# A change to a kernel

A Trainium2 kernel in raw Bass. Each change is traced through the code before it is run; then its result is given, and at the end why.

## The inputs

From the reference program:

~~~python
D_MODEL = 1024
BATCH = 1
SEQ = 128
DEPTH = 4
DEC_BATCH = 1
DEC_SEQ = 128
PAST_LEN = 128
GRID_W = 64
N_MIXERS = 3
N_POOL_LAYERS = (DEPTH + 2) // 3
N_ATTN_LAYERS = (DEPTH + 1) // 3
N_FOURIER_LAYERS = DEPTH // 3
POOL_WINDOWS = (2, 4, 8, 16)
POOL_GROUPS = 4
POOL_CH = D_MODEL // POOL_GROUPS
HEAD_DIM = 64
N_HEADS = D_MODEL // HEAD_DIM
WIN_ROWS = 8
WIN_COLS = 16
FOURIER_GROUPS = 4
N_EXPERTS = 16
N_EXPERT_GROUPS = 4
EXPERTS_PER_GROUP = N_EXPERTS // N_EXPERT_GROUPS
TOP_K = 2
D_EXPERT = 512
EPS = 1e-6
ATTN_SCALE = HEAD_DIM ** -0.5
kernel_name = 'hybrid_pool_natten_fourier_moe_dit_step'
_drawn_inputs = setup_inputs
def setup_inputs(seed: int = 0) -> dict:
    key = jax.random.key(seed)
    kk = jax.random.split(key, 24)
    D = D_MODEL
    def nrm(k, shape, s):
        return jax.random.normal(k, shape, jnp.float32) * s
    return {
        'x_prompt': nrm(kk[0], (BATCH, SEQ, D), 1.0),
        'x_sample': nrm(kk[1], (DEC_BATCH, DEC_SEQ, D), 1.0),
        'cache_k': nrm(kk[2], (DEC_BATCH, N_ATTN_LAYERS, PAST_LEN, N_HEADS, HEAD_DIM), 1.0),
        'cache_v': nrm(kk[3], (DEC_BATCH, N_ATTN_LAYERS, PAST_LEN, N_HEADS, HEAD_DIM), 1.0),
        'c': nrm(kk[4], (DEC_BATCH, D), 1.0),
        'c_ctx': nrm(kk[5], (D,), 1.0),
        'ada_w': nrm(kk[6], (DEPTH, D, 6 * D), 0.5 * D ** -0.5),
        'ada_b': nrm(kk[7], (DEPTH, 6 * D), 0.01),
        'norm1_g': 1.0 + nrm(kk[8], (DEPTH, D), 0.1),
        'norm2_g': 1.0 + nrm(kk[9], (DEPTH, D), 0.1),
        'pool_w': nrm(kk[10], (N_POOL_LAYERS, POOL_GROUPS, POOL_CH, POOL_CH), POOL_CH ** -0.5),
        'pool_scale': 1.0 + nrm(kk[11], (N_POOL_LAYERS, D), 0.1),
        'attn_wqkv': nrm(kk[12], (N_ATTN_LAYERS, D, 3 * D), D ** -0.5),
        'attn_wo': nrm(kk[13], (N_ATTN_LAYERS, D, D), D ** -0.5),
        'attn_rpb': nrm(kk[14], (N_ATTN_LAYERS, N_HEADS, 2 * WIN_ROWS - 1, 2 * WIN_COLS - 1), 0.1),
        'fourier_w': nrm(kk[15], (N_FOURIER_LAYERS, D, D), D ** -0.5),
        'router_w': nrm(kk[16], (D, N_EXPERTS), D ** -0.5),
        'router_b': nrm(kk[17], (N_EXPERTS,), 0.01),
        'moe_w_gate': nrm(kk[18], (DEPTH, N_EXPERTS, D, D_EXPERT), D ** -0.5),
        'moe_w_up': nrm(kk[19], (DEPTH, N_EXPERTS, D, D_EXPERT), D ** -0.5),
        'moe_w_down': nrm(kk[20], (DEPTH, N_EXPERTS, D_EXPERT, D), D_EXPERT ** -0.5),
        'final_norm_g': 1.0 + nrm(kk[21], (D,), 0.1),
    }
def setup_inputs(seed=0):
    import zlib
    import numpy as np
    out = dict(_drawn_inputs(seed))
    spreads = {}
    factors = {}
    for name, (base, spread) in spreads.items():
        noise = np.random.default_rng([zlib.crc32(name.encode()), seed]).standard_normal(out[name].shape)
        drawn = base * np.exp(spread * noise) if base else spread * noise
        out[name] = __import__('jax').numpy.asarray(drawn.astype(out[name].dtype))
    for name, factor in factors.items():
        out[name] = (out[name] * factor).astype(out[name].dtype)
    return out
~~~

## The kernel

This version passes the check below. Parts that the changes do not touch are left out, as marked.

~~~python
from contextlib import ExitStack
import numpy as np
import concourse.bass as bass
from concourse import mybir
F32 = mybir.dt.float32
F32R = mybir.dt.float32r
I32 = mybir.dt.int32
ALU = mybir.AluOpType
ACT = mybir.ActivationFunctionType
AX_X = mybir.AxisListType.X
P = 128
D = 1024
DB = D // P
SEQ = 128
NSEQ = 2
T = NSEQ * SEQ
DEPTH = 4
HEADS = 16
HD = 64
# ... lines 20 to 22 left out
NG = E // GROUP
F = 512
FB = F // P
SLOTS = 64
# ... lines 27 to 32 left out
KINDS = [l % 3 for l in range(DEPTH)]
HALF = D // 2
RING = 12
UNIT = 2048
THIRDS = 3
ADA_UNITS = DB
def ada_units(t):
    return [("ada", t, b) for b in range(ADA_UNITS)]
def matrix_units(name, c):
# ... lines 42 to 53 stand in the diff
    for kind, h in ([("gate", 0), ("up", 0), ("gate", 1), ("up", 1)] if block == "gu" else [("dn", 0), ("dn", 1)])
]
NU = len(GROUP_UNITS)
AT_IN_GROUP = {u: i for i, u in enumerate(GROUP_UNITS)}
LAYER_UNITS = NG * NU
UNIT_AT, EXPERTS_AT, FIRST_OF_LAYER = {}, [], []
_n = 0
for _l in range(DEPTH):
# ... lines 62 to 64 left out
        _n += 1
    EXPERTS_AT.append(_n)
# ... lines 67 to 78 stand in the diff
VALS = NSEQ * NG + NSEQ
def host_constants():
    i = np.arange(P)
    base = np.zeros((P, C_END), np.float32)
# ... lines 83 to 122 left out
def build(nc, x_prompt, x_sample, cache_k, cache_v, c, c_ctx, ada_w, ada_b, norm1_g, norm2_g, pool_w,
# ... lines 124 to 127 left out
    with ctx:
        def sb(name, shape, dt=F32, stack=ctx):
            return stack.enter_context(nc.sbuf_tensor(name, shape, dt))
        def sem(name):
            return ctx.enter_context(nc.semaphore(name))
        x = sb("x", [P, NSEQ, D])
        ring = sb("ring", [P, RING, UNIT])
        const = sb("const", [P, C_END])
        mods = sb("mods", [P, DEPTH, 6 * DB, NSEQ])
        amul = sb("amul", [P, DEPTH, 2, DB, NSEQ])
# ... lines 138 to 141 left out
        gb = sb("gb", [P, NSEQ, D])
        y = gb[:, 0, :].rearrange("p (s d) -> p s d", s=NSEQ)
        g2x = sb("g2x", [P, NSEQ, HALF])
        grow = sb("grow", [P, 2, 512])
# ... lines 146 to 169 left out
        ident = const[:, C_IDENT:C_IDENT + P]
# ... lines 171 to 174 left out
        before = const[:, C_BEFORE:C_BEFORE + 16]
# ... lines 176 to 179 left out
            hT = sb("hT", [P, DB, T], F32, moe)
            xh = sb("xh", [P, NSEQ, D], F32, moe)
# ... lines 182 to 193 left out
        with ExitStack() as at:
            sb("at_hT", [P, DB, T], F32, at)
            soft = sb("soft", [P, 2, 2, 3 * P], F32, at)
            pT = sb("pT", [P, 2, 2, 3 * P], F32, at)
            qT = sb("qT", [P, DB, T], F32, at)
            kT = sb("kT", [P, DB, T], F32, at)
            vtok = sb("vtok", [P, NSEQ, D], F32, at)
            ckT = sb("ckT", [P, DB, SEQ], F32, at)
            bias = sb("bias", [P, HEADS, P], F32, at)
            ck = sb("ck", [P, D], F32, at)
            cv = sb("cv", [P, D], F32, at)
# ... lines 205 to 209 left out
        with ExitStack() as pl:
            sb("pl_hT", [P, DB, T], F32, pl)
            sb("pl_xh", [P, NSEQ, D], F32, pl)
            ztok = sb("ztok", [P, 4, NSEQ, 256], F32, pl)
            sb("pl_experts", [P, 8 * D], F32, pl)
            kpool = sb("kpool", [P, 4, P], F32, pl)
            vrow = sb("vrow", [P, P], F32, pl)
            rpad = sb("rpad", [HEADS, 3, P], F32, pl)
# ... lines 218 to 224 stand in the diff
        part_sums = xh[:, 0, 0:T]
        oT, knew = hT, ck
        gain = hT[:, 0:4, :].rearrange("p b t -> p (b t)")
        ps = ctx.enter_context(nc.psum_tensor("ps", [P, 8, 512], F32))
# ... lines 229 to 243 left out
        s_mod = sem("s_mod")
        s_grow = sem("s_grow")
        s_bc1 = sem("s_bc1")
        s_gb = sem("s_gb")
        s_bc2 = sem("s_bc2")
        s_g2x = sem("s_g2x")
# ... lines 250 to 253 left out
        s_xha = sem("s_xha")
        s_xhd = sem("s_xhd")
        s_hp = sem("s_hp")
        s_ha = sem("s_ha")
        s_hd = sem("s_hd")
# ... lines 259 to 279 left out
        s_o = sem("s_o")
# ... lines 281 to 286 stand in the diff
        s_out0 = sem("s_out0")
# ... lines 288 to 321 left out
        CLOSES = [1, 3, 5, 7, 17, 19]
# ... lines 323 to 328 stand in the diff
        @block.sync
# ... lines 330 to 436 left out
        def _(ac):
# ... lines 438 to 451 left out
            def normed_rows(n, src):
# ... lines 453 to 457 left out
                for r in range(2):
                    nc.scalar.activation(xh[:, 0, r * HALF:(r + 1) * HALF], src[r], ACT.Copy, scale=rs[:, 0:1]).then_inc(s_xha, 1)
# ... lines 460 to 467 left out
            def new_rows():
                for r in range(2):
                    nc.scalar.activation(X_ROWS[r], SUMS[r], ACT.Copy).then_inc(s_xa, 1)
# ... lines 471 to 493 stand in the diff
                    ac.wait_ge(s_z, 3 * j + g + 1)
                    nc.scalar.activation(ztok[:, g, :, :].rearrange("p s n -> p (s n)"), ps[:, B_ACC + g, :],
                                         ACT.Copy).then_inc(s_za, 1)
# ... lines 497 to 501 left out
            def projected(l):
                for i in range(4):
                    ac.wait_ge(s_xr, XR_BEFORE[l] + i + 1)
                    cc, s = i // 2, i % 2
                    square(x[:, s, cc * HALF:(cc + 1) * HALF], s, cc, cc * HALF, HALF)
            def attention(l, base):
                def empty(i, dst, src):
                    nc.scalar.activation(dst, src, ACT.Copy).then_inc(s_ja, 1)
                def part(i):
                    return ps[:, job_bank(i), :].rearrange("p (d t) -> p d t", d=2)
                for i in (0, 2):
                    ac.wait_ge(s_job, JOB_DONE[i])
                    empty(i, qT[:, 2 * i:2 * i + 2, :], part(i))
# ... lines 515 to 521 stand in the diff
                for n in range(2):
                    ac.wait_ge(s_job, JOB_DONE[K_TURNS + n])
                    empty(K_TURNS + n, knew[:, n * 512:(n + 1) * 512], ps[:, job_bank(K_TURNS + n), :])
# ... lines 525 to 531 stand in the diff
                        for half, (a, b) in enumerate(((0, P), (P, 3 * P))):
# ... lines 533 to 536 left out
                def copy_turned(hp):
# ... lines 538 to 540 left out
                    nc.scalar.activation(pT[:, hp % 2, :, :], ps[:, 0:2, 0:3 * P], ACT.Copy).then_inc(s_pts, 1)
# ... lines 542 to 544 left out
                for hp in range(PAIRS):
                    if hp + 1 < PAIRS:
# ... lines 547 to 564 stand in the diff
                    ac.wait_ge(s_kv, 32)
                nc.scalar.preload_act_table(ACT.Sigmoid)
                def high(i):
                    ac.wait_ge(s_tok, 4 * l + i + 1)
                    m = (i % 2) * 64
                    nc.scalar.activation(h_hi[:, i // 2, :].rearrange("p (b m) -> p b m", b=DB)[:, :, m:m + 64],
                                         ps[:, TOKEN_BANKS[i], :].rearrange("p (m b) -> p b m", b=DB), ACT.Copy).then_inc(s_thi, 1)
# ... lines 572 to 614 left out
            for l in range(DEPTH):
# ... lines 616 to 619 left out
                    normed_rows(0, X_ROWS)
# ... lines 621 to 627 stand in the diff
                    mixer_pool(l)
                elif KINDS[l] == 1:
                    attention(l, base)
                else:
# ... lines 632 to 639 stand in the diff
                n = ac.value_load(rounds[0:1, l:l + 1], min_val=1, max_val=MAX_ROUNDS)
# ... lines 641 to 647 left out
        def _(v):
            links = [0]
            def link(ins):
                links[0] += 1
                ins.then_inc(s_link, 1)
# ... lines 653 to 673 left out
            def normed_rows():
                for r in range(2):
                    v.tensor_scalar(xh[:, 1, r * HALF:(r + 1) * HALF], X_ROWS[r], rs[:, 1:2], None, ALU.mult).then_inc(s_xhd, 1)
            def new_rows(l, base):
# ... lines 678 to 681 left out
                link(v.scalar_tensor_tensor(xh[:, 1, HALF:D], X_ROWS[1], 1.0, X_ROWS[1], ALU.mult, ALU.mult,
                                            accum_out=ssq[:, 1, 1:2]))
# ... lines 684 to 694 stand in the diff
            def ada_rows(t, l, base):
                v.wait_ge(s_used, used(UNIT_AT[("ada", t, ADA_UNITS - 1)], l, base))
                v.wait_ge(s_adab[t % 2], 64 * (t // 2 + 1))
                v.tensor_tensor(rows[:, :], ps[:, B_ADA, :], adabr[:, t % 2, :], ALU.add).then_inc(s_rows, 1)
                of, cc = t // THIRDS, t % THIRDS
                if cc > 0:
                    v.wait_ge(s_rows, t + 1)
                half = slice(0, 64) if cc == 1 else slice(64, 128)
                if cc == 1 and KINDS[of] == 0:
                    v.wait_ge(s_psr, 32 * (of // 3 + 1))
                    v.tensor_tensor(grow[half, of % 2, :], rows[half, :], psr[half, :], ALU.mult).then_inc(s_grow, 1)
                elif cc > 0:
                    v.tensor_copy(grow[half, of % 2, :], rows[half, :]).then_inc(s_grow, 1)
            def ada_mods(t):
                of, cc = t // THIRDS, t % THIRDS
                v.wait_ge(s_adat, t + 1)
                ins = v.tensor_copy(mods[:, of, cc * 16:(cc + 1) * 16, :].rearrange("p (j m) s -> p j m s", j=4),
                                    ps[:, B_ADA, :].rearrange("p (m j r) -> p j m r", m=4, j=4)[:, :, :, 0:NSEQ])
                if cc == 1:
                    ins.then_inc(s_mod, 1)
                else:
                    link(ins)
                    which = cc // 2
                    gain = vecs[:, 16 + which * 32 + of * DB:16 + which * 32 + (of + 1) * DB]
                    v.scalar_tensor_tensor(amul[:, of, which, :, :], mods[:, of, (1 + 3 * which) * DB:(2 + 3 * which) * DB, :], 1.0,
                                           gain.unsqueeze(2).to_broadcast([P, DB, NSEQ]), ALU.add, ALU.mult).then_inc(s_mod, 1)
            def add_piece(bank_piece, gate, piece):
                link(v.tensor_tensor(gate, bank_piece, gate, ALU.mult))
                v.tensor_tensor(piece, piece, gate, ALU.add).then_inc(s_xr, 1)
            def mixer_pool(l):
                j = l // 3
                v.wait_ge(s_z, 3 * j + 2)
                v.tensor_copy(ztok[:, 1, :, :].rearrange("p s n -> p (s n)"), ps[:, B_ACC + 1, :]).then_inc(s_zd, 1)
                v.wait_ge(s_used, used(UNIT_AT[("pool", j, 0)], l, bases[l]))
                v.tensor_copy(ztok[:, 3, :, :].rearrange("p s n -> p (s n)"), ps[:, B_ACC + 3, :]).then_inc(s_zd, 1)
            def pool_added(l):
                j = l // 3
                v.wait_ge(s_gb, 4 * (l + 1))
# ... lines 733 to 746 stand in the diff
                base = bases[l]
                def closed(i, dst, src, cc):
                    v.wait_ge(s_used, used(UNIT_AT[("qkv", cc, 1)], l, base))
# ... lines 750 to 760 stand in the diff
                for b in range(4):
# ... lines 762 to 771 stand in the diff
                    if hp >= 2:
                        v.wait_ge(s_pt2, hp - 1)
                    banks = ps[:, 4 + 2 * par:6 + 2 * par, 0:3 * P]
# ... lines 775 to 780 left out
                    v.tensor_scalar(mstat[:, par, 1, :], mstat[:, par, 0, :], -1.0, None, ALU.mult).then_inc(s_max, 1)
                def normalise(hp):
# ... lines 783 to 785 left out
                    for half, (a, b) in enumerate(((0, P), (P, 3 * P))):
                        r = mstat[:, par, 0, half:4:2].unsqueeze(2).to_broadcast([P, 2, b - a])
                        ins = v.tensor_tensor(soft[:, par, :, a:b], soft[:, par, :, a:b], r, ALU.mult)
                    ins.then_inc(s_prob, 1)
                def copy_output(hp):
                    v.wait_ge(s_o, hp + 1)
                    v.tensor_copy(oT[:, hp, :], ps[:, 2, 0:T]).then_inc(s_os, 1)
# ... lines 793 to 795 left out
                for hp in range(PAIRS):
# ... lines 797 to 799 left out
                        copy_output(hp - 1)
# ... lines 801 to 815 stand in the diff
            def low(l, i):
# ... lines 817 to 822 left out
            def router(l):
                v.wait_ge(s_part, l + 1)
                v.tensor_copy(part_sums, ps[:, B_PART, 0:T]).then_inc(s_sums, 1)
# ... lines 826 to 831 left out
                at = 0
                for i in range(3):
                    m = 3 - i
                    ins = v.tensor_tensor(r_pair[:, :, at:at + m], sel[:, :, i:i + 1].to_broadcast([P, NSEQ * NG, m]),
# ... lines 836 to 864 left out
            def after_first_places(l):
# ... lines 866 to 869 left out
                for s in range(NSEQ):
                    ins = v.tensor_scalar(gx[:, :, s, :], r_w[:, s, :].rearrange("p (g e) -> p g e", g=NG),
                                          r_den[:, s:s + 1], None, ALU.mult)
                ins.then_inc(s_gx, 1)
            def rounds_of(l):
# ... lines 875 to 881 left out
                v.tensor_scalar(rounds[:, l:l + 1], r_cnt[:, 4:5], 1.0, None, ALU.add).then_inc(s_rounds, 1)
                v.wait_ge(s_rounds, l + 1)
            bases = [0]
            for l in range(DEPTH):
                base = bases[l]
                if l == 0:
                    norm_chain(0)
                    normed_rows()
                    ada_rows(0, 0, 0)
                    ada_mods(0)
                else:
# ... lines 893 to 907 stand in the diff
                    fourier(l)
                norm_chain(2 * l + 1)
                normed_rows()
# ... lines 911 to 921 stand in the diff
                def onehots(group, count):
# ... lines 923 to 982 left out
            for s in range(NSEQ):
                for r in range(2):
                    cols = slice(r * HALF, (r + 1) * HALF)
                    src = ps[:, B_ACC + r, :] if s == 0 else x[:, s, cols]
                    v.scalar_tensor_tensor(x[:, s, cols], src, rs[:, s:s + 1], gain[:, cols],
                                           ALU.mult, ALU.mult).then_inc(s_yo, 1)
        @block.tensor
        def _(pe):
# ... lines 991 to 993 left out
            def ada(t, a, b, l, base):
                if a == 0 and t > 0:
                    pe.wait_ge(s_mod, t)
                for i in range(a, b):
                    w = unit(UNIT_AT[("ada", t, i)], l, base)
                    for j in range(4):
# ... lines 1000 to 1005 stand in the diff
                    mm = pe.transpose(ps[:, B_ADA, m * P:(m + 1) * P], rows[:, m * P:(m + 1) * P], ident)
                mm.then_inc(s_adat, 1)
            def normed(n):
                for j in range(4):
# ... lines 1010 to 1040 stand in the diff
                sums_out(l)
                w = unit(UNIT_AT[("pool", j, 0)], l, base).rearrange("p (g b d) -> p g b d", g=4, b=2)
# ... lines 1043 to 1048 left out
            def pool_tokens(l):
                j = l // 3
                pe.wait_ge(s_kc, 16 if j == 0 else 48)
                for g in range(4):
                    if g % 2 == 0:
# ... lines 1054 to 1066 stand in the diff
                                mm = pe.matmul(ps[:, banks[2 * cc + s], :], src[:, 4 * h + b, s * SEQ:(s + 1) * SEQ],
# ... lines 1068 to 1072 left out
            def attention(l, base):
# ... lines 1074 to 1082 left out
                def by_channel(i, cc):
                    w = [unit(UNIT_AT[("qkv", cc, h)], l, base) for h in range(2)]
                    for n in range(2):
                        room(i + n)
                        for d in range(2):
                            for b in range(DB):
                                at = (b % 4) * 512 + (2 * n + d) * P
# ... lines 1090 to 1095 left out
                def by_token(i, cc):
                    w = [unit(UNIT_AT[("qkv", cc, h)], l, base) for h in range(2)]
                    for s in range(NSEQ):
                        room(i + s)
                        for b in range(DB):
                            at = (b % 4) * 512
# ... lines 1102 to 1105 left out
                        else:
# ... lines 1107 to 1119 stand in the diff
                for b in range(4):
                    room(FLIPS + b)
                    pe.matmul(ps[:, job_bank(FLIPS + b), :], kattn[:, 1, :], flat[:, b * 512:(b + 1) * 512],
# ... lines 1123 to 1130 left out
                for n in range(2):
                    room(K_TURNS + n)
# ... lines 1133 to 1160 stand in the diff
                        for i in range(3):
                            mm = pe.transpose(ps[:, e, i * P:(i + 1) * P], soft[:, hp % 2, e, i * P:(i + 1) * P], ident)
                    mm.then_inc(s_pt2, 1)
                def attend(hp):
# ... lines 1165 to 1177 stand in the diff
                for hp in range(PAIRS):
                    turn(hp)
# ... lines 1180 to 1222 stand in the diff
            def router(l, base):
                whole_h(2 * l + 1)
# ... lines 1225 to 1261 left out
                if l == 0:
                    ada(3, 4, ADA_UNITS, l, base)
                    ada_turn(3)
                    pe.wait_ge(s_mod, 4)
                pe.wait_ge(s_tlo, 4 * l + 4)
            pe.wait_ge(s_vec_in, 16 * N_VECTOR_LOADS)
            pe.transpose(ps[:, 0, 0:80], vrow[0:80, :], ident[0:80, 0:80]).then_inc(s_vt, 1)
            pe.wait_ge(s_cact, 1)
            base = 0
            for l in range(DEPTH):
                if l == 0:
# ... lines 1273 to 1301 stand in the diff
                    ada_turn(10)
                router(l, base)
                def group(it, g, first):
# ... lines 1305 to 1307 left out
                    at = EXPERTS_AT[l]
# ... lines 1309 to 1416 left out
                n = pe.value_load(rounds[0:1, l:l + 1], min_val=1, max_val=MAX_ROUNDS)
# ... lines 1418 to 1424 stand in the diff
_OUTS = [((1, 128, 1024), "float32"), ((1, 128, 1024), "float32"),
# ... lines 1426 to 1444 left out
~~~

## The check

Each version is built for the chip and then run in the instruction-level simulator with its race detector on. The run must end, and the outputs must be finite and agree with the reference within bounds. A version can fail by a data race, a semaphore race, a deadlock, NaN or inf, wrong values, a read of memory that it has not written, or a refusal by the build. The simulator fills memory that was never written with NaN and refuses most reads of bytes that still belong to an earlier tile. The race detector takes semaphore waits and drains, with what follows from them, as order. Queue order serves between TensorE's matmuls and transposes, except in the row-tile case below; on another engine it does not order a compute instruction's write after an earlier compute instruction's read, whatever the distance. It also counts as data races, when nothing orders them, two engines on one PSUM bank and 32-partition quadrant, reads included; two matmuls from different row tiles of one tiling mode into one bank and quadrant; and two Pool instructions in which different Q7 cores both read or both write the same 16 partitions, the cores being counted from each operand's start partition. A wait on an engine's compute instruction covers its earlier compute instructions. Most reads of SBUF or PSUM bytes last written under another tensor's name are refused, padding included.

## Change 1, to the kernel above

~~~diff
--- before.py
+++ after.py
@@ -42,12 +42,13 @@
     return [(name, c, h) for h in range(2)]
 BEFORE_EXPERTS = [
     ada_units(0) + [("pool", 0, 0)] + ada_units(1) + ada_units(2) + ada_units(3),
-    matrix_units("qkv", 0) + ada_units(4)[:4] + matrix_units("qkv", 1) + ada_units(4)[4:] + matrix_units("qkv", 2)
-    + matrix_units("qkv", 3) + ada_units(5) + matrix_units("qkv", 4) + matrix_units("qkv", 5)
-    + ada_units(6) + ada_units(7) + ada_units(8) + matrix_units("wo", 0) + matrix_units("wo", 1),
+    ada_units(4) + [u for c in range(6) for u in matrix_units("qkv", c)]
+    + ada_units(5) + ada_units(6) + ada_units(7) + ada_units(8)[:4]
+    + matrix_units("wo", 0) + matrix_units("wo", 1) + ada_units(8)[4:],
     ada_units(9) + matrix_units("four", 0) + ada_units(10)[:4] + matrix_units("four", 1) + ada_units(10)[4:],
-    [("pool", 1, 0)] + ada_units(11),
+    ada_units(11) + [("pool", 1, 0)],
 ]
+FILLS = {1: (4, [0, 2, 6, 8]), 2: (9, [0, 2, 5, 5]), 3: (11, [0, 2, 6, 8])}
 GROUP_UNITS = [
     (kind, e, h)
     for block, e in (("gu", 0), ("gu", 1), ("dn", 0), ("gu", 2), ("dn", 1), ("gu", 3), ("dn", 2), ("dn", 3))
@@ -67,12 +68,14 @@
     _n += LAYER_UNITS
 B_GU, B_T, B_Y, B_G, B_ACC = 0, 1, 2, 3, 4
 B_ADA = B_G
-HT_BANKS = [0, B_ACC]
+HT_BANKS = [[0, 1, 2, 0], [B_ACC, B_ACC + 1, B_ACC + 2, B_ACC + 3]]
 B_PART, B_LOG, TOKEN_BANKS = 0, B_Y, [B_ACC, B_ACC + 1, B_ACC + 2, B_T]
 JOB_BANKS = [0, 4, 5, 6, 7]
+GATE_BANKS = [[(0, 1, 6), (0, 1, 7)] if kind == 1 else [(0, 1, 2), (0, 1, 2)] for kind in KINDS]
 SQUARES = [2, 8, 3, 4, 3, 4, 3, 8, 3]
 SQUARES_BY = [sum(SQUARES[:n + 1]) for n in range(2 * DEPTH + 1)]
 PIECES = [1, 4, 2, 2, 2, 2, 2, 4, 2]
+TURNED_BEFORE = [n - (n > 4) for n in range(2 * DEPTH)]
 GROWN_BY = {3 * l + c: 2 * l + c for l in range(DEPTH) for c in (1, 2)}
 C_IDENT, C_TRI, C_ONES, C_IOTA, C_SEL = 0, 128, 256, 384, 512
 C_LIMITS, C_BEFORE, C_THRESH, C_PARTS, C_END = 1024, 1027, 1043, 1083, 1099
@@ -218,7 +221,7 @@
         with ExitStack() as fr:
             sb("fr_hT", [P, DB, T], F32, fr)
             sb("fr_xh", [P, NSEQ, D], F32, fr)
-            ftok = sb("ftok", [P, NSEQ, 4, 512], F32, fr)
+            fsum = sb("fsum", [P, 2, DB, T], F32, fr)
             fT = sb("fT", [P, DB, T], F32, fr)
             sb("fr_experts", [P, 4 * D], F32, fr)
             kfour = sb("kfour", [P, 2 * P + 1024], F32, fr)
@@ -281,6 +284,7 @@
         s_os = sem("s_os")
         s_f1 = sem("s_f1")
         s_f1a = sem("s_f1a")
+        s_f1s = sem("s_f1s")
         s_f1d = sem("s_f1d")
         s_f2 = sem("s_f2")
         s_f2a = sem("s_f2a")
@@ -323,6 +327,7 @@
         JOB_DONE = [sum(1 for k in range(i + 1) if k not in CLOSES) for i in range(len(JOBS))]
         FLIPS, CK_TURNS, K_TURNS, V_JOBS = 8, 12, 14, 16
         XR_BEFORE = [0, 4, 8, 12]
+        SPECTRUM_BANKS = [6, 7, 4, 5]
         def job_bank(i):
             return JOB_BANKS[i % len(JOB_BANKS)]
         block = ctx.enter_context(nc.Block())
@@ -471,23 +476,27 @@
             def modulated(l, which, n):
                 ac.wait_ge(s_mod, 3 * l + (1 if which == 0 else 3))
                 for j in (0, 2):
-                    ac.wait_ge(s_hp, 4 * n + j + 1)
+                    ac.wait_ge(s_hp, 4 * TURNED_BEFORE[n] + j + 1)
                     for b in (2 * j, 2 * j + 1):
                         for s in range(NSEQ):
                             at = (b % 2) * T + s * SEQ
-                            ins = nc.scalar.activation(hT[:, b, s * SEQ:(s + 1) * SEQ], ps[:, HT_BANKS[n % 2] + j, at:at + SEQ],
+                            ins = nc.scalar.activation(hT[:, b, s * SEQ:(s + 1) * SEQ], ps[:, HT_BANKS[n % 2][j], at:at + SEQ],
                                                        ACT.Identity, scale=amul[:, l, which, b, s:s + 1],
                                                        bias=mods[:, l, 3 * which * DB + b, s:s + 1])
                     ins.then_inc(s_ha, 1)
+            def first_gate_rows(l, s):
+                for j in range(2):
+                    ac.wait_ge(s_bc1, 4 * l + 2 * s + j + 1)
+                    nc.scalar.activation(gb[:, s, j * HALF:(j + 1) * HALF], ps[:, GATE_BANKS[l][s][j], :],
+                                         ACT.Copy).then_inc(s_gb, 1)
+            def second_gate_row(l, s):
+                ac.wait_ge(s_bc2, 2 * l + s + 1)
+                nc.scalar.activation(g2x[:, s, :], ps[:, GATE_BANKS[l][s][2], :], ACT.Copy).then_inc(s_g2x, 1)
             def gate_rows(l):
-                for i in range(4):
-                    ac.wait_ge(s_bc1, 4 * l + i + 1)
-                    nc.scalar.activation(gb[:, i // 2, (i % 2) * HALF:(i % 2 + 1) * HALF], ps[:, 1 + i % 2, :],
-                                         ACT.Copy).then_inc(s_gb, 1)
-            def second_gate_rows(l):
                 for s in range(NSEQ):
-                    ac.wait_ge(s_bc2, 2 * l + s + 1)
-                    nc.scalar.activation(g2x[:, s, :], ps[:, 1 + s, :], ACT.Copy).then_inc(s_g2x, 1)
+                    first_gate_rows(l, s)
+                    if l > 0:
+                        second_gate_row(l, s)
             def mixer_pool(l):
                 j = l // 3
                 for g in (0, 2):
@@ -515,7 +524,6 @@
                 for i in (4, 6):
                     ac.wait_ge(s_job, JOB_DONE[i])
                     empty(i, kT[:, 2 * (i - 4):2 * (i - 4) + 2, :], part(i))
-                gate_rows(l)
                 for n in range(2):
                     ac.wait_ge(s_job, JOB_DONE[CK_TURNS + n])
                     empty(CK_TURNS + n, ckT[:, 4 * n:4 * n + 4, :].rearrange("p d t -> p (d t)"), ps[:, job_bank(CK_TURNS + n), :])
@@ -525,7 +533,6 @@
                 for cc in range(2):
                     ac.wait_ge(s_job, JOB_DONE[V_JOBS + 2 * cc])
                     empty(V_JOBS + 2 * cc, vtok[:, 0, cc * 512:(cc + 1) * 512], ps[:, job_bank(V_JOBS + 2 * cc), :])
-                second_gate_rows(l)
                 def exps(hp):
                     ac.wait_ge(s_max, hp + 1)
                     for e in range(2):
@@ -547,18 +554,24 @@
                         copy_turned(hp + 1)
                     if hp + 2 < PAIRS:
                         exps(hp + 2)
+                gate_rows(l)
                 nc.scalar.preload_act_table(ACT.Sqrt)
                 projected(l)
+            def token_sums(l):
+                ac.wait_ge(s_mod, 3 * l + 1)
+                for b in range(0, DB, 2):
+                    ac.wait_ge(s_f1, b + 1)
+                    for s in range(NSEQ):
+                        ins = nc.scalar.activation(fsum[:, :, b, s * SEQ:(s + 1) * SEQ],
+                                                   ps[:, b % 3, s * T:(s + 1) * T].rearrange("p (i n) -> p i n", i=2),
+                                                   ACT.Copy, scale=amul[:, l, 0, b, s:s + 1])
+                    ins.then_inc(s_f1a, 1)
             def fourier(l):
-                for i in range(0, 8, 2):
-                    ac.wait_ge(s_f1, i + 1)
-                    nc.scalar.activation(ftok[:, i // 4, i % 4, :], ps[:, job_bank(i), :], ACT.Copy).then_inc(s_f1a, 1)
-                gate_rows(l)
-                second_gate_rows(l)
                 for g in range(4):
                     ac.wait_ge(s_f2, g + 1)
-                    nc.scalar.activation(fT[:, 2 * g:2 * g + 2, :], ps[:, job_bank(8 + g), :].rearrange("p (d t) -> p d t", d=2),
+                    nc.scalar.activation(fT[:, 2 * g:2 * g + 2, :], ps[:, SPECTRUM_BANKS[g], :].rearrange("p (d t) -> p d t", d=2),
                                          ACT.Copy).then_inc(s_f2a, 1)
+                gate_rows(l)
                 projected(l)
             def router(l):
                 if KINDS[l] == 1:
@@ -621,7 +634,10 @@
                 else:
                     squares_of_sums(l, base)
                     normed_rows(2 * l, SUMS)
-                modulated(l, 0, 2 * l)
+                if KINDS[l] == 2:
+                    token_sums(l)
+                else:
+                    modulated(l, 0, 2 * l)
                 if l > 0:
                     new_rows()
                 if KINDS[l] == 0:
@@ -632,8 +648,9 @@
                     fourier(l)
                 normed_rows(2 * l + 1, X_ROWS)
                 modulated(l, 1, 2 * l + 1)
-                if KINDS[l] == 0:
-                    second_gate_rows(l)
+                if l == 0:
+                    for s in range(NSEQ):
+                        second_gate_row(l, s)
                 router(l)
                 group(l, ac.snap(base + 0), True)
                 ac.wait_ge(s_rounds, l + 1)
@@ -684,11 +701,11 @@
             def modulated(l, which, n):
                 v.wait_ge(s_mod, 3 * l + (1 if which == 0 else 3))
                 for j in (1, 3):
-                    v.wait_ge(s_hp, 4 * n + j + 1)
+                    v.wait_ge(s_hp, 4 * TURNED_BEFORE[n] + j + 1)
                     for b in (2 * j, 2 * j + 1):
                         for s in range(NSEQ):
                             at = (b % 2) * T + s * SEQ
-                            ins = v.tensor_scalar(hT[:, b, s * SEQ:(s + 1) * SEQ], ps[:, HT_BANKS[n % 2] + j, at:at + SEQ],
+                            ins = v.tensor_scalar(hT[:, b, s * SEQ:(s + 1) * SEQ], ps[:, HT_BANKS[n % 2][j], at:at + SEQ],
                                                   amul[:, l, which, b, s:s + 1], mods[:, l, 3 * which * DB + b, s:s + 1],
                                                   ALU.mult, ALU.add)
                     ins.then_inc(s_hd, 1)
@@ -733,14 +750,15 @@
                 for g in range(4):
                     v.wait_ge(s_pm, 4 * j + g + 1)
                     cols = slice(g * 256, (g + 1) * 256)
-                    add_piece(ps[:, (0, 4, 5, 6)[g], :].rearrange("p (s n) -> p s n", s=NSEQ), gb[:, :, cols],
+                    add_piece(ps[:, B_ACC + g, :].rearrange("p (s n) -> p s n", s=NSEQ), gb[:, :, cols],
                               x[:, :, cols])
             def projected(l, name, done_before, banks):
-                v.wait_ge(s_gb, 4 * (l + 1))
                 for cc in range(2):
                     cols = slice(cc * HALF, (cc + 1) * HALF)
+                    v.wait_ge(s_gb, 4 * l + 2)
                     v.wait_ge(s_out0, done_before + cc + 1)
                     add_piece(ps[:, banks[2 * cc], :], gb[:, 0, cols], x[:, 0, cols])
+                    v.wait_ge(s_gb, 4 * l + 4)
                     v.wait_ge(s_used, used(UNIT_AT[(name, cc, 1)], l, bases[l]))
                     add_piece(ps[:, banks[2 * cc + 1], :], gb[:, 1, cols], x[:, 1, cols])
             def attention(l):
@@ -750,11 +768,11 @@
                     v.tensor_copy(dst, src).then_inc(s_jd, 1)
                 def part(i):
                     return ps[:, job_bank(i), :].rearrange("p (d t) -> p d t", d=2)
+                ada_rows(4, l, base)
                 closed(1, qT[:, 2:4, :], part(1), 0)
+                ada_mods(4)
                 closed(3, qT[:, 6:8, :], part(3), 1)
-                ada_rows(4, l, base)
                 closed(5, kT[:, 2:4, :], part(5), 2)
-                ada_mods(4)
                 closed(7, kT[:, 6:8, :], part(7), 3)
                 v.wait_ge(s_ck, 48)
                 mask = kattn[:, 0, :].unsqueeze(1).to_broadcast([P, 4, P])
@@ -762,10 +780,8 @@
                     v.wait_ge(s_job, JOB_DONE[FLIPS + b])
                     v.tensor_tensor(bias[:, 4 * b:4 * b + 4, :], ps[:, job_bank(FLIPS + b), :].rearrange("p (h k) -> p h k", h=4),
                                     mask, ALU.add).then_inc(s_jd, 1)
-                ada_rows(5, l, base)
                 closed(17, vtok[:, 1, 0:512], ps[:, job_bank(17), :], 4)
                 closed(19, vtok[:, 1, 512:1024], ps[:, job_bank(19), :], 5)
-                ada_mods(5)
                 def scale_bias_max(hp):
                     par = hp % 2
                     v.wait_ge(s_sc, hp + 1)
@@ -801,15 +817,26 @@
                     if hp + 2 < PAIRS:
                         scale_bias_max(hp + 2)
                     if hp in (2, 4, 6):
-                        ada_mods(5 + hp // 2)
+                        ada_mods(4 + hp // 2)
                     if hp in (1, 3, 5):
-                        ada_rows(6 + hp // 2, l, base)
+                        ada_rows(5 + hp // 2, l, base)
                 copy_output(PAIRS - 1)
                 projected(l, "wo", 0, (4, 5, 6, 7))
+            def token_sums(l):
+                v.wait_ge(s_mod, 3 * l + 1)
+                for b in range(1, DB, 2):
+                    v.wait_ge(s_f1, b + 1)
+                    for s in range(NSEQ):
+                        ins = v.tensor_scalar(fsum[:, :, b, s * SEQ:(s + 1) * SEQ],
+                                              ps[:, b % 3, s * T:(s + 1) * T].rearrange("p (i n) -> p i n", i=2),
+                                              amul[:, l, 0, b, s:s + 1], None, ALU.mult)
+                    ins.then_inc(s_f1d, 1)
+                    if b % 4 == 3:
+                        v.wait_ge(s_f1a, (b + 1) // 2)
+                        v.wait_ge(s_f1d, (b + 1) // 2)
+                        first = fsum[:, 0, b - 3:b + 1, :].rearrange("p b (s n) -> p b s n", s=NSEQ)[:, :, :, 0]
+                        v.scalar_tensor_tensor(first, mods[:, l, b - 3:b + 1, :], SEQ ** 0.5, first, ALU.mult, ALU.add).then_inc(s_f1s, 1)
             def fourier(l):
-                for i in range(1, 8, 2):
-                    v.wait_ge(s_f1, i + 1)
-                    v.tensor_copy(ftok[:, i // 4, i % 4, :], ps[:, job_bank(i), :]).then_inc(s_f1d, 1)
                 ada_rows(9, l, bases[l])
                 ada_mods(9)
                 projected(l, "four", 2, (4, 5, 6, 7))
@@ -893,15 +920,18 @@
                     new_rows(l, base)
                     norm_chain(2 * l)
                     normed_rows()
-                modulated(l, 0, 2 * l)
+                if KINDS[l] == 2:
+                    token_sums(l)
+                else:
+                    modulated(l, 0, 2 * l)
                 if KINDS[l] == 0:
+                    if l == 3:
+                        ada_rows(11, l, base)
                     mixer_pool(l)
                     if l == 0:
                         ada_rows(1, 0, 0)
                         ada_mods(1)
                     pool_added(l)
-                    if l == 3:
-                        ada_rows(11, l, base)
                 elif KINDS[l] == 1:
                     attention(l)
                 else:
@@ -911,11 +941,15 @@
                 if l == 0:
                     ada_rows(2, 0, 0)
                     ada_mods(2)
+                if l == 1:
+                    ada_rows(8, l, base)
                 if l == 2:
                     ada_rows(10, l, base)
                 if l == 3:
                     ada_mods(11)
                 modulated(l, 1, 2 * l + 1)
+                if l == 1:
+                    ada_mods(8)
                 if l == 2:
                     ada_mods(10)
                 router(l)
@@ -1000,6 +1034,9 @@
                         mm = pe.matmul(ps[32 * j:32 * (j + 1), B_ADA, :], cact[:, i, :], w[:, j * 512:(j + 1) * 512],
                                        start=(i == 0), stop=(i == ADA_UNITS - 1))
                     mm.then_inc(s_used, 1)
+            def fill(l, part, base):
+                t, ends = FILLS[l]
+                ada(t, ends[part], ends[part + 1], l, base)
             def ada_turn(t):
                 pe.wait_ge(s_rows, t + 1)
                 for m in range(4):
@@ -1010,31 +1047,37 @@
                     if j % 2 == 0:
                         pe.wait_ge(s_xha, 2 * n + j // 2 + 1)
                         pe.wait_ge(s_xhd, 2 * n + j // 2 + 1)
+                    if n % 2 == 0 and j == 3:
+                        pe.wait_ge(s_ha, 2 * TURNED_BEFORE[n] + 1)
                     for b in (2 * j, 2 * j + 1):
                         for s in range(NSEQ):
                             at = (b % 2) * T + s * SEQ
-                            mm = pe.transpose(ps[:, HT_BANKS[n % 2] + j, at:at + SEQ], xh[:, s, b * P:(b + 1) * P], ident)
+                            mm = pe.transpose(ps[:, HT_BANKS[n % 2][j], at:at + SEQ], xh[:, s, b * P:(b + 1) * P], ident)
                     mm.then_inc(s_hp, 1)
             def sums_out(l):
                 if l > 0:
                     pe.wait_ge(s_xa, 2 * l)
                     pe.wait_ge(s_xd, 2 * l)
             def whole_h(n):
-                pe.wait_ge(s_ha, 2 * n + 2)
-                pe.wait_ge(s_hd, 2 * n + 2)
-            def first_gates(l):
+                pe.wait_ge(s_ha, 2 * TURNED_BEFORE[n] + 2)
+                pe.wait_ge(s_hd, 2 * TURNED_BEFORE[n] + 2)
+            def first_gates(l, s):
                 pe.wait_ge(s_grow, GROWN_BY[3 * l + 1])
-                for i in range(4):
-                    if i >= 2:
-                        pe.wait_ge(s_gb, 4 * l + i - 1)
-                    pe.matmul(ps[:, 1 + i % 2, :], const[0:64, C_SEL + i * P:C_SEL + (i + 1) * P], grow[0:64, l % 2, :],
+                if s == 1:
+                    pe.wait_ge(s_gb, 4 * l + 2)
+                for j in range(2):
+                    at = C_SEL + (2 * s + j) * P
+                    pe.matmul(ps[:, GATE_BANKS[l][s][j], :], const[32 * j:32 * (j + 1), at:at + P], grow[32 * j:32 * (j + 1), l % 2, :],
                               start=True, stop=True).then_inc(s_bc1, 1)
-            def second_gates(l):
+            def second_gates(l, s):
                 pe.wait_ge(s_grow, GROWN_BY[3 * l + 2])
-                pe.wait_ge(s_gb, 4 * l + 4)
-                for s in range(NSEQ):
-                    pe.matmul(ps[:, 1 + s, :], const[64:128, C_SEL + s * P:C_SEL + (s + 1) * P], grow[64:128, l % 2, :],
-                              start=True, stop=True).then_inc(s_bc2, 1)
+                if s == 1:
+                    pe.wait_ge(s_g2x, 2 * l + 1)
+                pe.matmul(ps[:, GATE_BANKS[l][s][2], :], const[64:128, C_SEL + s * P:C_SEL + (s + 1) * P], grow[64:128, l % 2, :],
+                          start=True, stop=True).then_inc(s_bc2, 1)
+            def gates(l, s):
+                first_gates(l, s)
+                second_gates(l, s)
             def mixer_pool(l, base):
                 j = l // 3
                 whole_h(2 * l)
@@ -1054,13 +1097,17 @@
                         pe.wait_ge(s_za, 2 * j + g // 2 + 1)
                     else:
                         pe.wait_ge(s_zd, 2 * j + g // 2 + 1)
-                    pe.matmul(ps[:, (0, 4, 5, 6)[g], :], kpool[:, g, :], ztok[:, g, :, :].rearrange("p s n -> p (s n)"),
+                    pe.matmul(ps[:, B_ACC + g, :], kpool[:, g, :], ztok[:, g, :, :].rearrange("p s n -> p (s n)"),
                               start=True, stop=True).then_inc(s_pm, 1)
             def project(l, base, name, src, banks, between=None):
                 for cc in range(2):
                     if cc == 1 and between is not None:
                         between()
                     for s in range(NSEQ):
+                        if (cc, s) == (0, 1):
+                            gates(l, 1)
+                        if cc == 1 and banks[2 * cc + s] == GATE_BANKS[l][s][2]:
+                            pe.wait_ge(s_g2x, 2 * l + s + 1)
                         for h in range(2):
                             w = unit(UNIT_AT[(name, cc, h)], l, base)
                             for b in range(4):
@@ -1107,13 +1154,10 @@
                             mm.then_inc(s_used, 2)
                 whole_h(2 * l)
                 by_channel(0, 0)
-                ada(4, 0, 4, l, base)
+                ada_turn(4)
                 by_channel(2, 1)
-                ada(4, 4, ADA_UNITS, l, base)
                 by_channel(4, 2)
-                ada_turn(4)
                 by_channel(6, 3)
-                first_gates(l)
                 pe.wait_ge(s_ck, 48)
                 pe.wait_ge(s_bias, 16 * 6)
                 flat = braw[:, :, :].rearrange("p h k -> p (h k)")
@@ -1133,28 +1177,21 @@
                     for i in range(4):
                         mm = pe.transpose(ps[:, job_bank(K_TURNS + n), i * P:(i + 1) * P], kT[:, 4 * n + i, 0:SEQ], ident)
                     mm.then_inc(s_job, 1)
-                ada(5, 0, ADA_UNITS, l, base)
                 by_token(16, 4)
                 by_token(18, 5)
-                ada_turn(5)
-                second_gates(l)
                 pe.wait_ge(s_ja, EMPTIED_BY[-1][0])
                 pe.wait_ge(s_jd, EMPTIED_BY[-1][1])
                 def scores(hp):
                     if hp >= 2:
                         pe.wait_ge(s_max, hp - 1)
-                    for e in range(2):
-                        part = slice(e * HD, (e + 1) * HD)
-                        bank = ps[:, 4 + 2 * (hp % 2) + e, :]
-                        q_ctx, q_lat = qT[part, hp, 0:SEQ], qT[part, hp, SEQ:T]
-                        pe.matmul(bank[:, 0:P], q_ctx, kT[part, hp, 0:SEQ], start=True, stop=True)
-                        pe.matmul(bank[:, P:2 * P], q_lat, kT[part, hp, SEQ:T], start=True, stop=True)
-                        mm = pe.matmul(bank[:, 2 * P:3 * P], q_lat, ckT[part, hp, :], start=True, stop=True)
+                    for i, (q, keys) in enumerate(((qT[:, hp, 0:SEQ], kT[:, hp, 0:SEQ]), (qT[:, hp, SEQ:T], kT[:, hp, SEQ:T]),
+                                                   (qT[:, hp, SEQ:T], ckT[:, hp, :]))):
+                        for e in range(2):
+                            part = slice(e * HD, (e + 1) * HD)
+                            mm = pe.matmul(ps[:, 4 + 2 * (hp % 2) + e, i * P:(i + 1) * P], q[part], keys[part], start=True, stop=True)
                     mm.then_inc(s_sc, 1)
                 def turn(hp):
                     pe.wait_ge(s_prob, hp + 1)
-                    if hp == 0:
-                        pe.wait_ge(s_g2x, 2 * l + 2)
                     if hp >= 1:
                         pe.wait_ge(s_pts, hp)
                     for e in range(2):
@@ -1165,13 +1202,11 @@
                     pe.wait_ge(s_pts, hp + 1)
                     if hp >= 1:
                         pe.wait_ge(s_os, hp)
-                    for e in range(2):
-                        cols = slice((2 * hp + e) * HD, (2 * hp + e + 1) * HD)
-                        out = ps[e * HD:(e + 1) * HD, 2, :]
-                        p = pT[:, hp % 2, e, :]
-                        pe.matmul(out[:, 0:SEQ], vtok[:, 0, cols], p[:, 0:P], start=True, stop=True)
-                        pe.matmul(out[:, SEQ:T], vtok[:, 1, cols], p[:, P:2 * P], start=True, stop=False)
-                        mm = pe.matmul(out[:, SEQ:T], cv[:, cols], p[:, 2 * P:3 * P], start=False, stop=True)
+                    for i, (at, values) in enumerate(((0, vtok[:, 0, :]), (SEQ, vtok[:, 1, :]), (SEQ, cv[:, :]))):
+                        for e in range(2):
+                            cols = slice((2 * hp + e) * HD, (2 * hp + e + 1) * HD)
+                            mm = pe.matmul(ps[e * HD:(e + 1) * HD, 2, at:at + SEQ], values[:, cols], pT[:, hp % 2, e, i * P:(i + 1) * P],
+                                           start=(i < 2), stop=(i != 1))
                     mm.then_inc(s_o, 1)
                 scores(0)
                 scores(1)
@@ -1180,43 +1215,50 @@
                     if hp + 2 < PAIRS:
                         scores(hp + 2)
                     if hp in (2, 4, 6):
-                        ada_turn(5 + hp // 2)
+                        ada_turn(4 + hp // 2)
                     if hp < 6:
-                        ada(6 + hp // 2, 4 * (hp % 2), 4 * (hp % 2) + 4, l, base)
+                        ada(5 + hp // 2, 4 * (hp % 2), 4 * (hp % 2) + 4, l, base)
+                    if hp == 7:
+                        ada(8, 0, 4, l, base)
                     attend(hp)
+                gates(l, 0)
                 pe.wait_ge(s_os, PAIRS)
                 project(l, base, "wo", oT, (4, 5, 6, 7))
+                ada(8, 4, ADA_UNITS, l, base)
             def fourier(l, base):
-                whole_h(2 * l)
+                n = 2 * l
                 pe.wait_ge(s_kc, 32)
+                for b in range(DB):
+                    if b % 4 == 0:
+                        pe.wait_ge(s_xha, 2 * n + b // 4 + 1)
+                        pe.wait_ge(s_xhd, 2 * n + b // 4 + 1)
+                    if b >= 3:
+                        if b % 2:
+                            pe.wait_ge(s_f1a, (b - 3) // 2 + 1)
+                        else:
+                            pe.wait_ge(s_f1d, (b - 3) // 2 + 1)
+                    for s in range(NSEQ):
+                        mm = pe.matmul(ps[:, b % 3, s * T:(s + 1) * T], xh[:, s, b * P:(b + 1) * P], kfour[:, 0:2 * P],
+                                       start=True, stop=True)
+                    mm.then_inc(s_f1, 1)
                 chan = kfour[:, 2 * P:].rearrange("p (b n) -> p b n", b=2)
-                for i in range(8):
-                    s, g = i // 4, i % 4
-                    if i >= 5:
-                        if (i - 5) % 2 == 0:
-                            pe.wait_ge(s_f1a, (i - 5) // 2 + 1)
-                        else:
-                            pe.wait_ge(s_f1d, (i - 5) // 2 + 1)
-                    for b in range(2):
-                        mm = pe.matmul(ps[:, job_bank(i), :], hT[:, 2 * g + b, s * SEQ:(s + 1) * SEQ], chan[:, b, :],
-                                       start=(b == 0), stop=(b == 1))
-                    mm.then_inc(s_f1, 1)
-                    if i == 0:
-                        sums_out(l)
-                    ada(9, i, i + 1, l, base)
-                first_gates(l)
-                second_gates(l)
-                ada_turn(9)
-                pe.wait_ge(s_f1a, 4)
-                pe.wait_ge(s_f1d, 4)
+                sums_out(l)
+                ada(9, 5, ADA_UNITS, l, base)
+                pe.wait_ge(s_f1s, 1)
                 for g in range(4):
+                    if g == 2:
+                        pe.wait_ge(s_f1s, 2)
                     for d in range(2):
-                        for s in range(NSEQ):
-                            out = ps[:, job_bank(8 + g), (2 * d + s) * SEQ:(2 * d + s + 1) * SEQ]
-                            pe.matmul(out, ftok[:, s, g, d * P:(d + 1) * P], kfour[:, 0:P], start=True, stop=False)
-                            mm = pe.matmul(out, ftok[:, s, g, 256 + d * P:256 + (d + 1) * P], kfour[:, P:2 * P],
-                                           start=False, stop=True)
-                    mm.then_inc(s_f2, 1)
+                        for i in range(2):
+                            for b in range(2):
+                                mm = pe.matmul(ps[:, SPECTRUM_BANKS[g], d * T:(d + 1) * T],
+                                               chan[:, b, i * 256 + d * P:i * 256 + (d + 1) * P], fsum[:, i, 2 * g + b, :],
+                                               start=(i == 0 and b == 0), stop=(i == 1 and b == 1))
+                        if d == 1:
+                            mm.then_inc(s_f2, 1)
+                    if g == 2:
+                        ada_turn(9)
+                gates(l, 0)
                 pe.wait_ge(s_f2a, 4)
                 project(l, base, "four", fT, (4, 5, 6, 7), lambda: ada(10, 0, 4, l, base))
                 ada(10, 4, ADA_UNITS, l, base)
@@ -1273,29 +1315,34 @@
                     ada(0, 0, ADA_UNITS, 0, 0)
                     ada_turn(0)
                     pe.wait_ge(s_mod, 1)
-                normed(2 * l)
+                if KINDS[l] != 2:
+                    normed(2 * l)
+                if l > 0:
+                    fill(l, 2, base)
                 if KINDS[l] == 0:
                     mixer_pool(l, base)
                     if l == 0:
                         pool_tokens(l)
                         ada(1, 0, ADA_UNITS, l, base)
                         ada_turn(1)
-                        first_gates(l)
+                        first_gates(l, 0)
+                        first_gates(l, 1)
                         ada(2, 0, 4, l, base)
                         normed(2 * l + 1)
                         ada(2, 4, ADA_UNITS, l, base)
-                        second_gates(l)
+                        second_gates(l, 0)
+                        second_gates(l, 1)
                         ada_turn(2)
                     else:
-                        first_gates(l)
+                        gates(l, 0)
                         pool_tokens(l)
-                        ada(11, 0, ADA_UNITS, l, base)
-                        second_gates(l)
+                        gates(l, 1)
                         ada_turn(11)
                         normed(2 * l + 1)
                 elif KINDS[l] == 1:
                     attention(l, base)
                     normed(2 * l + 1)
+                    ada_turn(8)
                 else:
                     fourier(l, base)
                     normed(2 * l + 1)
@@ -1418,7 +1465,11 @@
                 with pe.Fori(1, n * NG) as k:
                     combine = group(pe.snap(base + k), pe.snap(k & (NG - 1)), False)
                 base = pe.snap(base + n * NG)
+                if l + 1 < DEPTH:
+                    fill(l + 1, 0, base)
                 combine(GROUP - 1, pe.snap(base * 8), 1)
+                if l + 1 < DEPTH:
+                    fill(l + 1, 1, base)
 _INS = ["x_prompt", "x_sample", "cache_k", "cache_v", "c", "c_ctx", "ada_w", "ada_b", "norm1_g", "norm2_g", "pool_w",
         "pool_scale", "attn_wqkv", "attn_wo", "attn_rpb", "fourier_w", "router_w", "router_b", "moe_w_gate", "moe_w_up",
         "moe_w_down", "final_norm_g"]
~~~

### Trace

1. The hunks, in order.
 - Unit order: `ada` 4, 9 and 11 move to the front of their layers, `ada(8)` splits round `wo`. `FILLS` is new.
 - `HT_BANKS` becomes lists (even n: 0,1,2,0), `GATE_BANKS` is 0,1 plus 6/7 (layer 1) or 2, and `TURNED_BEFORE` renumbers `s_hp`, `s_ha`, `s_hd`.
 - `ftok` becomes `fsum`; `s_f1s` and `SPECTRUM_BANKS` are new.
 - ScalarE: gate copies split per sequence, moved in attention and Fourier; `token_sums` replaces `modulated` for layer 2; second gate rows of layer 0 stay after `modulated(l, 1, ...)`.
 - VectorE: `ada_rows`/`ada_mods` shifted, `token_sums`, split `s_gb` waits.
 - TensorE: `fill`, gates per sequence with an `s_g2x` wait, score and attend order swapped, Fourier rewritten, fills at the end of a layer.

2. Unit order. Layer 1 lists ada4, qkv 0..5, ada5, 6, 7, ada8[:4], wo, ada8[4:]. TensorE consumes `fill` 0:2, 2:6, 6:8 of t=4, then the qkv jobs, then at hp 0..5 `ada(5 + hp // 2, ...)` = 5,5,6,6,7,7, at hp 7 `ada(8, 0, 4)`, then wo, then `ada(8, 4, ...)`. The orders agree. Layer 2 takes 0:2, 2:5, an empty 5:5, then 5:8 inside `fourier`. Layer 3 takes all of t=11, then pool. All match.

3. `HT_BANKS` even: does j=3 overwrite bank 0 before it is read? Bank 0 of j=0 is read by ScalarE, whose first `s_ha` increment is count `2*TURNED_BEFORE[n]+1`. TensorE waits for exactly that at j == 3. `TURNED_BEFORE` is 0,1,2,3,4,4,5,6, so n=5 expects four earlier turnings, which is right with n=4 skipped.

4. `fsum`. It occupies 2*8*256*4 = 16384 bytes, as did `ftok` (2*4*512*4). First stage: bank b % 3; b=3 waits `s_f1a` 1 (b=0), b=4 waits `s_f1d` 1 (b=1), b=7 waits `s_f1a` 3 (b=4). The shift addition at b=3 waits 2 and 2, at b=7 4 and 4, so `fsum` of four blocks is complete. `s_f1s` 1 covers g 0 and 1; 2 covers g 2 and 3. The pairing of the cosine and sine parts equals the old pairing. The shift factor `SEQ ** 0.5` depends on the scaling of `kfour`, built in omitted lines.

5. Spectrum banks 6,7,4,5 are written after `sums_out(l)`, and bank b % 3 reads are over once `s_f1s` is 2, which precedes `gates(l, 0)` on banks 0,1,2. Project banks 4 to 7 follow `s_f2a` 4.

6. Attention. Do interleaved halves clash? In `scores`, e=0 and e=1 are different row tiles but write banks 4+2*(hp%2)+e, so different banks. In `attend` the halves write partitions 0-63 and 64-127 of bank 2. The Trainium skill's PSUM page says `first_mm` clears only the quadrants written, so the i=1 start and the i=2 accumulation of each half stay paired. Layer 1's gate banks 6 and 7 are reused by project only after `s_g2x` 3 and 4.

7. `first_gates` now uses rows 32j to 32j+31. `ada` puts column chunk j at partitions 32j, and gate chunk j goes to `gb[:, s, j*HALF...]`, with selector 2s+j. Banks 0 and 1 keep the two row tiles apart.

8. Pool tokens now write `B_ACC + g`; g=0 waits `s_za` (bank 4 copied), g=1 waits `s_zd` (bank 5), g=2 and g=3 the second counts. Each bank is free when overwritten.

9. Now the layer 0 gate order. Both second rows share bank 2: `GATE_BANKS[0]` is (0,1,2), (0,1,2). Hence the new line in `second_gates`: `if s == 1: pe.wait_ge(s_g2x, 2 * l + 1)`. At l=0, s=1 this waits for `s_g2x` >= 1. Who raises it, and is that instruction reachable?

10. `s_g2x` is incremented in `second_gate_row`. `gate_rows(0)` skips it through `if l > 0:`. The layer 0 call is in the ScalarE main loop: `normed_rows(1, X_ROWS)`, `modulated(0, 1, 1)`, then `if l == 0: for s in range(NSEQ): second_gate_row(l, s)`.

11. `modulated(0, 1, 1)` starts with `ac.wait_ge(s_mod, 3 * l + (1 if which == 0 else 3))`, that is `s_mod` >= 3. Each `ada_mods(t)` adds one, and t=0 and t=1 have given 2. The third comes from VectorE's `ada_mods(2)`, which begins `v.wait_ge(s_adat, t + 1)`, that is `s_adat` >= 3.

12. `s_adat` 3 comes from TensorE's `ada_turn(2)`. The layer 0 sequence is `normed(2 * l + 1)`, `ada(2, 4, ADA_UNITS, ...)`, `second_gates(l, 0)`, `second_gates(l, 1)`, `ada_turn(2)`. So TensorE stands at `second_gates(0, 1)` on `s_g2x` >= 1 before it reaches `ada_turn(2)`.

13. Could something else break the ring? `ada_turn` with t=2 is called only at that place. An omitted ScalarE line could matter only if it raised `s_g2x` earlier, and the removed `second_gate_rows` likewise raised it only after `modulated` in layer 0. The old code wrote banks 1 + s and waited only for `s_gb` 4, so it had no such edge. The ring is TensorE on `s_g2x`, ScalarE on `s_mod`, VectorE on `s_adat`, back to TensorE. It closes on every schedule.

14. Remaining places. At l=3, `gates(3, 0)` needs `s_grow` 8 from `ada_rows(11)`, moved ahead of VectorE's `mixer_pool`, so it is reachable. For l >= 1 `second_gate_row` lies inside `gate_rows`, with no wait on the later `s_mod`. The fills write bank 3 before the last `combine`; the omitted group lines decide whether the experts' use of bank 3 is over.

15. Weighing: the ring in layer 0 is met before any fill, attention or Fourier code, and is certain. The fill question and the `kfour` scaling lie later and are open. The forecast is a deadlock in layer 0 at `second_gates(0, 1)`, with `s_g2x` at 0, `s_mod` at 2 and `s_adat` at 2.

Verdict before the run: it deadlocks (chance of passing: 3 in 100).

### Result

The version deadlocked.

~~~text
DeadlockException: Deadlock detected!
simulate(): machine quiescent with 19 timeline(s) still parked — deadlock:
  Core 0: DVE waits for PE, PE waits for ACT, ACT waits for DVE.
  The program has branches, so an instruction said to be still to come may never run.
  Core 0: DVE is stuck at I-3350 (TensorCopy, kernel.py:728): s_adat (Sem125) is 2 and must be >= 3. PE I-5251 (Matmult, kernel.py:1043) would add 1, but comes 4 instructions after I-5246, where PE is stuck; 9 more instructions would add to it.
  Core 0: PE is stuck at I-5246 (Matmult, kernel.py:1076): s_g2x (Sem131) is 0 and must be >= 1. ACT I-2133 (Activation, kernel.py:494) would add 1, but comes 9 instructions after I-2122, where ACT is stuck; 7 more instructions would add to i
~~~

## Trying a fix

Steps 12 and 13 found it. PE I-5246 is `second_gates(0, 1)` waiting for `s_g2x` 1, and DVE I-3350 is `ada_mods(2)` with `s_adat` at 2 of 3. The repair must issue `ada_turn(2)` before that wait; layers 1 to 3 lack this ring.

~~~diff
--- before.py
+++ after.py
@@ -1331,7 +1331,7 @@
                         normed(2 * l + 1)
                         ada(2, 4, ADA_UNITS, l, base)
+                        ada_turn(2)
                         second_gates(l, 0)
                         second_gates(l, 1)
-                        ada_turn(2)
                     else:
                         gates(l, 0)
~~~

`ada_turn(2)` needs only `s_rows` 3, from the same `ada_rows(2)` that raises `s_grow` for the gates, so `s_mod` 3 follows and ScalarE reaches `second_gate_row`. It writes bank 3, the gates bank 2, and the wait guarding bank 2 stays. The risk lies later: the fills' use of bank 3 beside left-out expert lines, left-out waits on the renumbered `s_hp`, and the scaling of `kfour`. Chance of passing: 66 in 100.

The patched version passed the check.

The run confirms that the ring is gone and that no later fault shows in the simulator; the patched version was not run on a chip. The patch cures the fault: it swaps two issue orders, adds no wait and keeps the whole change. "The repair must issue `ada_turn(2)` before that wait" is too strong: ScalarE's layer 0 `second_gate_row` calls could instead precede `modulated(l, 1, 2 * l + 1)`.

## Why change 1 failed

The deciding rule comes from the code: a wait cannot be met by an increment that depends on later work of the same engine's stream. Before the change the two second gate rows had banks 1 and 2, so neither had to be copied out before the other was written, and `ada_turn(2)` could safely come last. A chip would hang too, since its engines run their own streams and meet only through semaphores.

The trace in hindsight. The forecast was right. Steps 9 to 12 decided it.

Step 13 has one false statement: the old code "waited only for `s_gb` 4". The removed function also waited `pe.wait_ge(s_grow, GROWN_BY[3 * l + 2])`, which is 2 in layer 0; the ring is unaffected.

Step 1 says that `ada` 4, 9 and 11 move to the front of their layers. Only 4 and 11 move: `ada_units(9)` stood first in layer 2 before the change, in a line that the diff leaves as it was.

Step 14 says "The fills write bank 3 before the last `combine`". Only `fill(l + 1, 0, base)` precedes it; `fill(l + 1, 1, base)` follows it, and part 2 runs in the next layer.

The bank 3 doubt in step 14 and the `kfour` scaling in step 4 rested on left-out lines. The patched version keeps both unchanged, so the check found no fault in them.

To carry over. When a change adds a wait, such as one for a shared PSUM bank to be copied out, trace what the awaited instruction itself waits for in each layer, and check that none of it depends on work the waiting engine issues later.
